# A change to a kernel

A Trainium2 kernel in raw Bass. Each change is traced through the code before it is run; then its result is given, and at the end why.

## The inputs

From the reference program:

~~~python
D_MODEL = 1024
BATCH = 1
SEQ = 256
DEPTH = 1
CHUNK = 64
N_MIXERS = 3
PLE_DIM = 256
D_FF = 4 * D_MODEL
NORM_EPS = 1e-6
SSM_GROUP = 16
SSM_GROUPS = D_MODEL // SSM_GROUP
SSM_STATE = 64
DT_MIN = 1e-3
DT_MAX = 1e-1
CONV_WIDTH = 3
FOX_HEAD_DIM = 64
FOX_HEADS = D_MODEL // FOX_HEAD_DIM
Q_BLOCK = 128
N_SSM_LAYERS = len(range(0, DEPTH, N_MIXERS))
N_CONV_LAYERS = len(range(1, DEPTH, N_MIXERS))
N_FOX_LAYERS = len(range(2, DEPTH, N_MIXERS))
DEPTH_2 = 2
GRID_W = 64
CTX_LEN = 256
HEAD_DIM = 64
BRANCH_WIDTH = D_MODEL // 2
FOURIER_GROUP_DIM = 64
FOURIER_GROUPS = BRANCH_WIDTH // FOURIER_GROUP_DIM
CONV_WIDTH_2 = BRANCH_WIDTH
CONV_KERNEL = 31
GQA_Q_HEADS = BRANCH_WIDTH // HEAD_DIM
GQA_GROUP = 4
GQA_KV_HEADS = GQA_Q_HEADS // GQA_GROUP
DIFF_QK_DIM = HEAD_DIM
DIFF_V_DIM = 2 * HEAD_DIM
DIFF_HEADS = BRANCH_WIDTH // DIFF_V_DIM
N_BRANCH = 4
FFN_HIDDEN = -(-8 * D_MODEL // (3 * 256)) * 256
ROPE_BASE = 10000.0
AXIS_ROT_DIM = HEAD_DIM // 2
EPS = 1e-6
def setup_inputs(seed=0):
    out = dict(first_inputs(seed))
    for name, value in second_inputs(seed + 1).items():
        if name != "x":
            out[name + "_2"] = value
    return out
def setup_inputs(seed=0):
    import zlib
    import numpy as np
    out = dict(_drawn_inputs(seed))
    spreads = {}
    factors = {'norm_ple': 8.0,
     'ssm_lam_re': 8.0,
     'ssm_lam_im': 2.874,
     'ssm_log_dt': 2.889,
     'ssm_b_re': 3.976,
     'ssm_b_im': 3.963,
     'ssm_c_re': 4.088,
     'ssm_c_im': 3.996,
     'norm_mix_2': 8.0,
     'conv_b_2': 8.0,
     'conv_ln_g_2': 8.0,
     'conv_ln_b_2': 8.0,
     'q_norm_2': 8.0,
     'k_norm_2': 8.0,
     'lam_q1_2': 4.267,
     'lam_k1_2': 3.067,
     'lam_q2_2': 3.862,
     'lam_k2_2': 5.504,
     'diff_norm_2': 8.0,
     'norm_ffn_2': 6.947,
     'final_norm_2': 2.908}
    for name, (base, spread) in spreads.items():
        noise = np.random.default_rng([zlib.crc32(name.encode()), seed]).standard_normal(out[name].shape)
        drawn = base * np.exp(spread * noise) if base else spread * noise
        out[name] = __import__('jax').numpy.asarray(drawn.astype(out[name].dtype))
    for name, factor in factors.items():
        out[name] = (out[name] * factor).astype(out[name].dtype)
    return out
~~~

## The kernel

This version passes the check below. Parts that the changes do not touch are left out, as marked.

~~~python
from contextlib import ExitStack, contextmanager
import numpy as np
import concourse.bass as bass
from concourse import mybir
F32 = mybir.dt.float32
F32R = mybir.dt.float32r
I32 = mybir.dt.int32
ALU = mybir.AluOpType
ACT = mybir.ActivationFunctionType
AX_X = mybir.AxisListType.X
P = 128
D = 1024
KD = D // P
# ... lines 14 to 18 left out
GROUPS, GH, STATE = 64, 16, 64
CH = 8
NCH = SEQ // CH
PAIRS = GROUPS // 2
# ... lines 23 to 31 left out
C_ID, C_DFT, C_DIM, C_ROPE, C_EYE, C_END = 0, 128, 1152, 1408, 1536, 1552
RING = 4
# ... lines 34 to 55 left out
class Tally:
    def __init__(self, eng, sem):
        self.eng, self.sem, self.n, self.it, self.per = eng, sem, 0, None, 0
    def add(self, ins):
        ins.then_inc(self.sem, 1)
        self.n += 1
        return ins
    def value(self):
        return self.n if self.it is None else self.it * self.per + self.n
    def wait(self):
        self.eng.wait_ge(self.sem, self.value())
    @contextmanager
    def loop(self, it, trips, per):
        start = self.n
        self.it, self.per = it, per
        yield
        assert self.n - start == per, (self.n - start, per)
        self.it, self.per, self.n = None, 0, start + trips * per
class Phase:
    def __init__(self, name, n, body, src, kts, cols, units=1):
        self.name, self.n, self.body, self.src, self.units = name, n, body, src, units
        self.kts, self.cols = kts, cols
def repeat(eng, trips, body, peel_first=False, peel_last=False):
# ... lines 79 to 88 left out
def build(nc, A, out):
    ctx = ExitStack()
    with ctx:
        base = [nc.sbuf_base]
        def at(name, shape, dt=F32, offset=None):
            off = base[0] if offset is None else offset
            off = (off + 31) // 32 * 32
            t = nc.alloc_sbuf_tensor_at(name, shape, dt, offset=off)
            size = 4
            for s in shape[1:]:
                size *= s
            if offset is None:
                base[0] = off + size
            return t, off, off + size
        def sb(name, shape, dt=F32):
            return at(name, shape, dt)[0]
        def sem(name):
            return ctx.enter_context(nc.semaphore(name))
        const = sb("const", [P, C_END])
        ones = sb("ones", [P, P])
# ... lines 109 to 111 left out
        sc = sb("sc", [P, KD, 2])
# ... lines 113 to 122 left out
        ident = const[:, C_ID:C_ID + P]
        gb = ctx.enter_context(nc.psum_tensor("gb", [P, 4, 512], F32))
        mb = ctx.enter_context(nc.psum_tensor("mb", [P, 4, 512], F32))
        def area(start, limit):
            o = [start]
            def take(name, shape, dt=F32):
                t, _, e = at(name, shape, dt, offset=o[0])
# ... lines 130 to 132 left out
            take.mark = o
# ... lines 134 to 138 left out
        lnat = part_a("lnat", [PAIRS, 4, P])
        sq32 = part_a("sq32", [NCH, D])
        part_b = area(arena0, arena0 + 20992)
        ksb = at("ksb", [GH, 32, P], F32, offset=part_b.mark[0])[0]
        F = part_b("F", [P, 2, 4, 2, CH, GH])
        tF = part_b("tF", [P, 8 * CH * GH])
        w1 = part_b("w1", [P, 4, 2, P])
        tE = part_b("tE", [P, 8 * (CH + 1) * GH])
        part_c = area(arena0 + 20992, arena0 + 32768)
        V = part_c("V", [P, NCH, 2, PAIRS])
        pwr = part_c("pwr", [P, CH, 2, PAIRS])
        tS = part_c("tS", [P, 3, 2, PAIRS])
        sst = part_c("sst", [NCH, 4, CH])
        part_d = area(arena0 + 32768, end)
        h32 = at("h32", [NCH, CH, D], F32, offset=part_d.mark[0])[0]
        E = part_d("E", [P, PAIRS, 2, CH + 1, GH])
        toep_at = part_d.mark[0]
        toep = part_d("toep", [P, GROUPS, P])
        hn = at("hn", [NCH, GROUPS, CH, GH], F32, offset=toep_at)[0]
        U = part_d("U", [P, GROUPS, NCH])
        s_at = part_d.mark[0]
        S = part_d("S", [P, NCH, 2, PAIRS])
        Bn = at("Bn", [P, 2, PAIRS, GH], F32, offset=s_at)[0]
        y_at = part_d.mark[0]
        ysb = part_d("ysb", [NCH, 2, CH, 8, GH])
        gainb = at("gainb", [NCH, D], F32, offset=y_at)[0]
        pw = part_d("pw", [P, CH + 1, 2, PAIRS])
# ... lines 166 to 171 stand in the diff
        part_m = area(arena1, end)
        th = part_m("th", [P, 2, 512])
        pr = part_m("pr", [P, 2, 512])
        diag = part_m("diag", [P, 4, P])
        sqr = part_m("sqr", [P, 4, 512])
        arena2 = part_m.mark[0]
# ... lines 178 to 184 left out
        assert cx_at >= part_p.mark[0]
# ... lines 186 to 189 left out
        cxnat = at("cxnat", [P, 2, D], F32, offset=cx_at)[0]
        PROBS = 6
        probs = at("probs", [P, PROBS, 512], F32, offset=arena1)[0]
        onat = at("onat", [P, 2, D], F32, offset=arena1)[0]
        sqr2 = over_pr("sqr2", [P, 4, 512])
        probt = at("probt", [P, 2, 512], F32, offset=arena1 + 12288)[0]
# ... lines 196 to 201 left out
        hid_at = part_2.mark[0]
        mix = part_2("mix", [P, KD, SEQ + CTX])
        lamv = at("lamv", [P, 4, 2 * 64], F32, offset=hid_at)[0]
        brh = part_2("brh", [P, 4, SEQ + CTX], F32R)
        brl = part_2("brl", [P, 4, SEQ + CTX], F32R)
        z_at = part_2.mark[0]
# ... lines 208 to 210 left out
        after_conv = z1.mark[0]
# ... lines 212 to 215 left out
        z2.mark[0] = after_conv
# ... lines 217 to 225 left out
        fhh = part_h("fhh", [P, FH, SEQ + CTX], F32R)
        fhl = part_h("fhl", [P, FH, SEQ + CTX], F32R)
        s_const = sem("const_loaded")
        s_nat = sem("naturals_loaded")
# ... lines 230 to 236 stand in the diff
        w_ready = sem("weights_lo_ready")
        mm_done = sem("half_block_multiplied")
        drained = [sem(f"unit_drained{i}") for i in range(2)]
        s_act = sem("act_step")
        s_dve = sem("dve_step")
        s_pool = sem("pool_step")
        s_ones = sem("ones_set")
# ... lines 244 to 258 left out
        s_E = sem("E_ready")
        s_ss = sem("squares_summed")
        s_h = sem("h_ready")
        s_U = sem("U_transposed")
# ... lines 263 to 268 stand in the diff
        s_Kd = sem("K_with_skip")
        s_T = sem("toeplitz_placed")
        s_T0 = sem("toeplitz_zeroed")
        s_Y = sem("Y_multiplied")
# ... lines 273 to 356 left out
        ada = [phase(f"ada{l}", 24, 4, lambda it, j, l=l: cols(wada[l], it * 1024 + j * 256), [KD] * 4, 256)
# ... lines 358 to 368 left out
        for l in range(LAYERS):
# ... lines 370 to 394 left out
            for half, (t0, nt, ns) in enumerate(((0, 12, (12,)), (12, 10, (8, 2)))):
# ... lines 396 to 402 left out
                q["f2", half] = phase(
                    f"ffn2_{l}{half}", 8, 4,
                    lambda it, j, t0=t0, nt=nt, f2v=f2v: f2v[:, t0:t0 + nt, bass.ds(it * 512 + j * P, P)],
                    [nt] * 4, P)
            L2.append(q)
        g0 = 0
        for p in phases:
            p.g0 = g0
            g0 += p.n
        ADA = p_glu.g0
        u0 = 0
        for p in phases[2:]:
            p.m0 = p.g0 - ADA
            p.u0 = u0
            u0 += p.n // p.units
        NBLK = g0
        kt_of = {}
        for p in phases:
            for i in range(p.n):
                kt_of[p.g0 + i] = p.kts[i % p.body]
        def rawv(slot, kt, ncol=256):
            return raw[:, slot, 0:kt * ncol].rearrange("p (k n) -> p k n", k=kt)
        def half_shape(p, j):
            return (p.kts[j], P) if p.cols == 256 else (p.kts[j] // 2, p.cols)
        def raw_half(p, j, h):
            kt, n = half_shape(p, j)
            r = rawv((p.g0 + j) % RING, p.kts[j], p.cols)
# ... lines 430 to 435 left out
        def load(sp, p, it):
            for j in range(p.body):
                g = p.g0 + j
                first = g + (it if isinstance(it, int) else 1) * p.body
# ... lines 440 to 446 stand in the diff
            if p.n > p.body:
                assert p.body % RING == 0
                eng.wait_ge(landed[g % RING], it * (p.body // RING * 16) + (g // RING + 1) * 16)
            else:
                eng.wait_ge(landed[g % RING], 16 * (g // RING + 1))
        block = ctx.enter_context(nc.Block())
        @block.sync
        def _(sp):
            sp.dma_start(const[:, :], A["consts"]).then_inc(s_const, 16)
# ... lines 456 to 464 left out
            sp.wait_ge(s_vz, 1)
            nd = 0
            for r, n, k in vec:
                sp.dma_start(vnat[r:r + k, 0, :], rows(n)).then_inc(s_nat, 16)
                nd += 1
            for l in range(LAYERS):
                sp.dma_start(vnat[0:TAPS * 4, 1 + l, :],
# ... lines 472 to 474 left out
            for n, k in vec3:
                sp.dma_start(vnat[r:r + k, 3, :], rows(n)).then_inc(s_nat, 16)
                r += k
                nd += 1
            sp.dma_start(lnat[:, 0, :], A["ssm_lam_re"][0].rearrange("(q g) p -> q (g p)", g=2)).then_inc(s_nat, 16)
            sp.dma_start(lnat[:, 1, :], A["ssm_lam_im"][0].rearrange("(q g) p -> q (g p)", g=2)).then_inc(s_nat, 16)
            sp.dma_start(lnat[:, 3, 0:2], A["ssm_log_dt"][0].rearrange("(q g) -> q g", g=2)).then_inc(s_nat, 16)
            nd += 3
            assert nd == NAT_SP
            for p in phases:
                if p.n // p.body >= 4:
                    repeat(sp, p.n // p.body, lambda it, p=p: load(sp, p, it), peel_first=(p is ada[0]))
                else:
                    for it in range(p.n // p.body):
                        load(sp, p, it)
            sp.wait_ge(s_out, 16 * 2)
# ... lines 491 to 500 left out
        def wait_drained(eng, p, it, j, more=0):
# ... lines 502 to 504 left out
        def it_min(it):
            return it if isinstance(it, int) else 0
# ... lines 507 to 515 left out
        def split_hi(act, g, h):
# ... lines 517 to 521 left out
            nc.scalar.copy(split_half(wh, p, j, h), raw_half(p, j, h)).then_inc(hi_ready, 1)
# ... lines 523 to 532 left out
        def gemm_act(act, p, evac, before=None):
            def turn(it):
                for j in range(p.body):
                    if before is not None:
                        before(it, j)
                    nxt = ahead(p, it, j)
                    if nxt is not None:
                        split_hi(act, nxt, 0)
                    evac(it, j)
                    if nxt is not None:
                        split_hi(act, nxt, 1)
# ... lines 544 to 584 left out
        def rsqrt(T1, ms, y, t, ib, total, scale, eps):
            def step(ins):
                T1.add(ins)
                T1.wait()
# ... lines 589 to 596 left out
        def rms_dve(dve, T1, n, dg, count, eps):
# ... lines 598 to 604 left out
            T1.wait()
            dve.sem_inc(s_dg, 1)
            dve.wait_ge(s_rb, n + 1)
        def squares(T1, ring, f, nf, ts, done=False):
# ... lines 609 to 611 left out
            T1.wait()
            ins = nc.vector.tensor_tensor(dst, xs, xs, ALU.mult)
            if f >= 2:
                T1.add(ins)
                T1.wait()
# ... lines 617 to 623 left out
        def operand_act(act, n, ring, shift=None):
            _, T, _ = NORMS[n]
            for k in range(KD):
                act.wait_ge(s_xn, op0[n] - KD + k + 1)
                if shift is None:
                    nc.scalar.copy(xh[:, k, 0:T], ring[:, k % 4, 0:T]).then_inc(s_xh, 1)
# ... lines 630 to 634 left out
        def norm_dve(dve, T1, n, gain, ring, dg, in_place=False, shift=None):
            _, T, _ = NORMS[n]
            rms_dve(dve, T1, n, dg, D, EPS)
            if in_place:
# ... lines 639 to 641 left out
                T1.wait()
# ... lines 643 to 684 left out
        def attend_pe(pe, l, kind):
            mine = items(l, kind)
            pe.wait_ge(s_qtc, TN[l, kind] + len(tlist(l, kind)))
            def scores(n):
                _, _, t, h, (k0, k1), c0 = ITEMS[n]
                for c in scores_of(n):
# ... lines 691 to 698 left out
                    nc.tensor.matmul(gb[:, c % 4, 0:k1 - k0], lhs, rhs, start=True, stop=True).then_inc(s_sm, 1)
# ... lines 700 to 733 left out
        def attend_act(act, l, kind):
# ... lines 735 to 745 left out
            def copies(n):
# ... lines 747 to 749 left out
                nc.scalar.copy(probt[:, n % 2, 0:nk(n)], mb[:, n % 2, 0:nk(n)]).then_inc(s_tc, 1)
# ... lines 751 to 755 left out
        def attend_dve(dve, D1, l, kind, o):
# ... lines 757 to 765 left out
            def difference(n):
# ... lines 767 to 769 left out
                D1.wait()
                D1.add(v.tensor_scalar(mx[:, 2, (c + 1) % 8:(c + 1) % 8 + 1], mx[:, 2, (c + 1) % 8:(c + 1) % 8 + 1],
                                       lamb[:, l:l + 1], None, ALU.mult))
                D1.wait()
                p0, p1 = probs[:, c % PROBS, 0:nk(n)], probs[:, (c + 1) % PROBS, 0:nk(n)]
                D1.add(v.tensor_scalar(p1, p1, mx[:, 2, (c + 1) % 8:(c + 1) % 8 + 1], None, ALU.mult))
                D1.wait()
                v.scalar_tensor_tensor(p0, p0, mx[:, 2, c % 8:c % 8 + 1], p1, ALU.mult, ALU.add).then_inc(s_wd, 1)
            def outs(n):
                _, _, t, h, _, c = ITEMS[n]
                if kind == "g":
                    D1.add(v.reciprocal(mx[:, 2, c % 8:c % 8 + 1], mx[:, 1, c % 8:c % 8 + 1]))
                    D1.wait()
# ... lines 783 to 920 left out
        def branch4(pe, l, b, before=None):
# ... lines 922 to 972 left out
        def ffn2_pe(pe, p, T):
            def turn(it):
                for j in range(p.body):
                    m, kt = p.m0 + j, p.kts[j]
                    wait_drained(pe, p, it, j)
                    o = unit_view(p, j, T)
                    for k in range(kt):
                        h, kk = divmod(k, kt // 2)
                        if kk == 0:
                            pe.wait_ge(w_ready, it * (2 * p.body) + (2 * m + h + 1))
                            H, L = split_half(wh, p, j, h), split_half(wl, p, j, h)
                        XH, XL = fhh[:, k, 0:T], fhl[:, k, 0:T]
                        nc.tensor.matmul(o, H[:, kk, :], XH, start=(k == 0), stop=False)
                        nc.tensor.matmul(o, H[:, kk, :], XL, start=False, stop=False)
                        ins = nc.tensor.matmul(o, L[:, kk, :], XH, start=False, stop=(k == kt - 1))
                        if kk == kt // 2 - 1:
                            ins.then_inc(mm_done, 1)
            repeat(pe, p.n // p.body, turn)
        def layer_act(act, l):
# ... lines 992 to 997 left out
            for s_ in range(nt // 2):
                i = s_ + 2 * l
                act.wait_ge(s_d1, i + 1)
                nc.scalar.copy(dft1[:, :, :], mb[:, :, :]).then_inc(s_d1c, 1)
# ... lines 1002 to 1004 left out
                for f in range(4):
                    nc.scalar.copy(brh[:, f, s_ * SEQ:(s_ + 1) * SEQ], mb[:, f, 0:SEQ]).then_inc(s_brh, 1)
# ... lines 1007 to 1015 left out
            for f in range(4):
                act.wait_ge(s_cs, 4 * l + f + 1)
                nc.scalar.copy(brh[:, f, 0:T], sqr2[:, f, 0:T]).then_inc(s_brh, 1)
# ... lines 1019 to 1032 left out
            for k in range(KD):
                nc.scalar.copy(xh[:, k, 0:T], mix[:, k, 0:T]).then_inc(s_mh, 1)
# ... lines 1035 to 1043 left out
        def ffn1_act(act, l, half, i, T):
# ... lines 1045 to 1059 left out
            for it in range(trips):
                for j in range(p.body):
                    nxt = ahead(p, it, j)
# ... lines 1063 to 1067 left out
        def back_act(act, l, b):
            T = layer_T(l)
            act.wait_ge(s_ott, 2 * l + b - 1)
            for f in range(4):
# ... lines 1072 to 1074 left out
                else:
                    nc.scalar.copy(brh[:, f, 0:T], src).then_inc(s_brh, 1)
        def layer_dve(dve, D1, l):
# ... lines 1078 to 1081 left out
            def step(ins):
                D1.add(ins)
                D1.wait()
# ... lines 1085 to 1102 left out
            D1.wait()
            def taps(k0, k1):
                for k in range(k0, k1):
                    for f in range(4):
# ... lines 1107 to 1112 left out
                        else:
                            dve.wait_ge(s_dve, D1.n - 3)
# ... lines 1115 to 1140 left out
            D1.wait()
            dve.sem_inc(s_cy, 1)
# ... lines 1143 to 1161 left out
            def head_norm(t_, w, ntk, gain):
# ... lines 1163 to 1169 left out
                D1.wait()
# ... lines 1171 to 1178 left out
                D1.wait()
            def rotate(t_, w):
# ... lines 1181 to 1193 left out
                D1.wait()
            def meanwhile(b, steps, share):
# ... lines 1196 to 1199 left out
                D1.wait()
                dve.sem_inc(s_qn, 1)
# ... lines 1202 to 1211 left out
            dve.sem_inc(s_oh, 1)
# ... lines 1213 to 1219 left out
            dve.sem_inc(s_qv, 1)
# ... lines 1221 to 1228 left out
            D1.wait()
# ... lines 1230 to 1234 left out
            D1.wait()
            dve.sem_inc(s_oh, 1)
            back_dve(dve, l, 3)
            branch_dve(3)
            D1.wait()
            dve.sem_inc(s_mx, 1)
# ... lines 1241 to 1264 left out
            for half in range(2):
                for i in range(1 + half):
                    p, f0 = q["f1", half, i], ffn_pair0(l, half, i)
                    t0 = 4 * 2 * i if half else 0
                    for it in range(p.n // p.body):
                        for j in range(0, p.body, 2):
# ... lines 1271 to 1278 left out
                            dve.sem_inc(drained[unit(p, j + 1)[0]], 1)
                            dve.sem_inc(s_fp, 1)
# ... lines 1281 to 1285 left out
            D1.wait()
            dve.sem_inc(s_res, 1)
# ... lines 1288 to 1300 left out
        def _(act):
# ... lines 1302 to 1309 left out
            act.dma_start(gainb[:, :], A["norm_mix"][0, :].partition_broadcast(NCH)).then_inc(s_bd, 16)
            act.dma_start(Db, A["ssm_d"][0].rearrange("(k g h) -> k g h", k=4, h=GH)
                          .partition_broadcast(GH)).then_inc(s_bd, 16)
# ... lines 1313 to 1316 left out
            nc.scalar.copy(sm[:, 0:3, :], mb[:, 1, 0:96].rearrange("p (a q) -> p a q", a=3)).then_inc(s_params, 1)
            act.wait_ge(s_params, 1)
            A1.add(nc.scalar.activation(sm[:, 3, :], sm[:, 2, :], ACT.Exp))
            A1.wait()
            act.sem_inc(s_dt, 1)
            nc.scalar.copy(vecs[:, :], mb[:, 0, :]).then_inc(s_params, 1)
            nc.scalar.copy(Ct[:, 0, :, :], mb[:, 2, :].rearrange("p (q h) -> p q h", h=GH)).then_inc(s_params, 1)
            nc.scalar.mul(Ct[:, 1, :, :], mb[:, 3, :].rearrange("p (q h) -> p q h", h=GH), -1.0).then_inc(s_params, 1)
            act.wait_ge(s_params, 4)
            A1.add(nc.scalar.activation(sc[:, :, 0:1], vecs[:, V_C:V_C + 8].rearrange("p (k o) -> p k o", o=1),
                                        ACT.Tanh, scale=0.5))
            A1.add(nc.scalar.activation(sc[:, :, 1:2], vecs[:, V_CC:V_CC + 8].rearrange("p (k o) -> p k o", o=1),
# ... lines 1329 to 1333 left out
            A1.wait()
            act.sem_inc(s_sin, 1)
            act.wait_ge(s_h32, 16)
            for j in range(CH):
                if j:
                    A1.wait()
                A1.add(nc.scalar.activation(sq32[:, :], h32[:, j, :], ACT.Square, accum_out=sst[:, 0, j:j + 1]))
            A1.wait()
            act.sem_inc(s_ss, 1)
            act.wait_ge(s_xt, 1)
            nc.scalar.copy(x[:, :, 0:SEQ], gb[:, :, :].rearrange("p b (k t) -> p (b k) t", k=2)).then_inc(s_x1, 1)
            act.wait_ge(s_pw, 1)
            for j in range(CH):
# ... lines 1347 to 1359 stand in the diff
                act.wait_ge(s_w1t, q + 1)
                if q >= 4:
# ... lines 1362 to 1369 stand in the diff
            act.wait_ge(s_T0, 1)
            for r in range(8):
                act.wait_ge(s_K, r + 1)
                if r == 4:
                    act.wait_ge(s_T, 16 * CH)
                g0_ = 8 * (r % 4)
                nc.scalar.copy(ksb[:, g0_:g0_ + 8, :].rearrange("p (g b) m -> p g b m", b=2),
# ... lines 1377 to 1390 stand in the diff
                    act.wait_ge(s_xl, d - 1)
                nc.scalar.copy(gl[:, d % 2, 0, :], yview(d)).then_inc(s_y, 1)
                nc.scalar.activation(gl[:, d % 2, 1, :], yview(d), ACT.Square).then_inc(s_y2, 1)
            def gelu_b(d):
# ... lines 1395 to 1398 left out
                nc.scalar.copy(xh[:, d, 0:SEQ], gl[:, d % 2, 3, :]).then_inc(s_xh, 1)
            for d in range(KD):
# ... lines 1401 to 1403 left out
                for b in range(2):
                    nc.scalar.copy(ysb[:, d % 2, :, b::2, :].rearrange("p j g h -> p g j h"),
                                   mb[0:NCH, 2 * (d % 2) + b, :].rearrange("p (g j h) -> p g j h", j=CH, h=GH))\
# ... lines 1407 to 1419 left out
            def relu(it, j):
# ... lines 1421 to 1424 left out
                nc.scalar.copy(hidh[:, bass.ds(it * 8 + 2 * j, 2), :], two(pr, j % 2, SEQ)).then_inc(s_rq, 1)
# ... lines 1426 to 1428 left out
            nc.scalar.copy(pth[:, :, :], mb[:, 3, :].rearrange("p (k t) -> p k t", k=2)).then_inc(s_ph, 1)
# ... lines 1430 to 1433 left out
            nc.scalar.copy(x[:, :, SEQ:SEQ + CTX], gb[:, :, :].rearrange("p b (k t) -> p (b k) t", k=2))\
# ... lines 1435 to 1447 left out
            for a in range(2):
                act.wait_ge(s_ot, a + 1)
                nc.scalar.copy(onat[:, a, :], mb[:, 2 * a:2 * a + 2, :].rearrange("p b n -> p (b n)")).then_inc(s_oc, 1)
# ... lines 1451 to 1453 left out
        def _(pool):
            nc.gpsimd.memset(vnat[:, :, :], 0.0).then_inc(s_vz, 1)
            nc.gpsimd.memset(ones[:, :], 1.0).then_inc(s_ones, 1)
            P1 = Tally(pool, s_pool)
# ... lines 1458 to 1461 left out
            for r in range(8):
                q = slice(4 * r, 4 * r + 4)
                pj = [pwr[:, :, ri, q].rearrange("p j q -> p q j").unsqueeze(3).to_broadcast([P, 4, CH, GH])
                      for ri in range(2)]
                bh = [Bb[:, ri, q, :].unsqueeze(2).to_broadcast([P, 4, CH, GH]) for ri in range(2)]
                tmp = tF[:, 0:4 * CH * GH].rearrange("p (q j h) -> p q j h", q=4, h=GH)
                if r >= 2:
                    pool.wait_ge(s_w1t, 4 * (r - 1))
                for ri, op in ((0, ALU.subtract), (1, ALU.add)):
                    Fr = F[:, r % 2, :, ri, :, :]
                    P1.add(nc.gpsimd.tensor_tensor(Fr, pj[0], bh[ri], ALU.mult))
                    P1.add(nc.gpsimd.tensor_tensor(tmp, pj[1], bh[1 - ri], ALU.mult))
                    P1.wait()
                    ins = nc.gpsimd.tensor_tensor(Fr, Fr, tmp, op)
                    if ri == 0:
                        P1.add(ins)
                        P1.wait()
                ins.then_inc(s_F, 1)
# ... lines 1480 to 1485 stand in the diff
                        m = p.m0 + j
                        for h in range(2):
                            pool.wait_ge(hi_ready, it * (2 * p.body) + (2 * m + h + 1))
                            nc.gpsimd.tensor_tensor(split_half(wl, p, j, h), raw_half(p, j, h),
                                                    split_half(wh, p, j, h).bitcast(F32), ALU.subtract)\
                                .then_inc(w_ready, 1)
                repeat(pool, p.n // p.body, turn)
        def gemm_pe(pe, p, T, X, need=None):
            def turn(it):
                for j in range(p.body):
                    m = p.m0 + j
                    kb = j % p.units
                    kt = p.kts[j]
                    if kb == 0:
                        wait_drained(pe, p, it, j)
                    g = gview(p, j, T)
                    for b in range(2):
                        pe.wait_ge(w_ready, it * (2 * p.body) + (2 * m + b + 1))
                        H, L = split_half(wh, p, j, b), split_half(wl, p, j, b)
                        for k in range(kt):
                            if need is not None and b == 0:
                                need(it, j, k)
                            XH, XL = X(j, kb * kt + k)
                            st, sp_ = kb == 0 and k == 0, kb == p.units - 1 and k == kt - 1
                            nc.tensor.matmul(g[:, b, :], H[:, k, :], XH, start=st, stop=False)
                            nc.tensor.matmul(g[:, b, :], H[:, k, :], XL, start=False, stop=False)
                            ins = nc.tensor.matmul(g[:, b, :], L[:, k, :], XH, start=False, stop=sp_)
                        ins.then_inc(mm_done, 1)
            repeat(pe, p.n // p.body, turn, peel_first=True)
# ... lines 1515 to 1520 stand in the diff
                    if a < 2 else None
            pe.wait_ge(s_ldt, 1)
            nc.tensor.transpose(mb[:, 1, 64:96], lnat[:, 2, :], ident[0:PAIRS, 0:PAIRS])
            for a in range(4):
                nc.tensor.transpose(mb[:, 0, a * P:a * P + P], vnat[:, a, :], ident)
            pe.wait_ge(s_cnat, 16 * 16)
            for ri in range(2):
                for r in range(4):
                    ins = nc.tensor.transpose(mb[:, 2 + ri, r * P:r * P + P], cnat[:, ri, r, :], ident)
            ins.then_inc(s_pt, 1)
            pe.wait_ge(s_xnat, 16)
            for k in range(KD):
                for a in range(2):
# ... lines 1534 to 1561 stand in the diff
                ins = nc.tensor.transpose(mb[:, g // 16, (g % 16) * NCH:(g % 16) * NCH + NCH],
                                          hn[:, g, :, :], ident[0:NCH, 0:NCH])
            ins.then_inc(s_U, 1)
            def w1_transposes(q):
# ... lines 1566 to 1569 left out
                for ri in range(2):
                    ins = nc.tensor.transpose(gb[:, 1 + q % 2, ri * P:ri * P + P],
                                              F[:, (q // 4) % 2, q % 4, ri, :, :], ident)
                ins.then_inc(s_w1t, 1)
            def v_products(q):
                pe.wait_ge(s_w1, q + 1)
                for ri in range(2):
                    for g in range(2):
                        c = (q % 8) * 64 + ri * 32
                        ins = nc.tensor.matmul(mb[64 * g:64 * g + 64, q // 8, c:c + NCH],
                                               w1[:, q % 4, ri, 64 * g:64 * g + 64], U[:, 2 * q + g, :],
                                               start=True, stop=True)
                ins.then_inc(s_w1u, 1)
            pe.wait_ge(s_Uc, 1)
            for q in range(PAIRS + 1):
                if q < PAIRS:
# ... lines 1586 to 1593 stand in the diff
                    pe.wait_ge(s_E, r // 2 + 1)
                if r >= 2:
                    pe.wait_ge(s_Kc, r - 1)
                for gg in range(8):
                    g = 8 * r + gg
                    q, h = g // 2, slice(64 * (g % 2), 64 * (g % 2) + 64)
                    o = mb[0:GH, 2 * (r % 2) + gg % 2, (gg // 2) * P:(gg // 2) * P + P]
# ... lines 1601 to 1611 stand in the diff
            def y_products(d):
                if d >= 2:
                    pe.wait_ge(s_Yc, 2 * (d - 1))
                for gg in range(8):
                    g = 8 * d + gg
                    q, h = g // 2, slice(64 * (g % 2), 64 * (g % 2) + 64)
                    o = mb[0:NCH, 2 * (d % 2) + gg % 2, (gg // 2) * P:(gg // 2) * P + P]
                    nc.tensor.matmul(o, U[:, g, :], toep[:, g, :], start=True, stop=False)
                    nc.tensor.matmul(o, S[h, :, 0, q], E[h, q, 0, 1:CH + 1, :], start=False, stop=False)
                    ins = nc.tensor.matmul(o, S[h, :, 1, q], E[h, q, 1, 1:CH + 1, :], start=False, stop=True)
                ins.then_inc(s_Y, 1)
            def y_transposes(d):
# ... lines 1624 to 1627 left out
                for j in range(CH):
                    ins = nc.tensor.transpose(o[:, :, j], ysb[:, d % 2, j, :, :], ident[0:NCH, 0:NCH])
# ... lines 1630 to 1637 left out
            def operand(n):
                def need(it, j, k):
                    if j == 0 and it_min(it) == 0 and isinstance(it, int):
# ... lines 1641 to 1645 left out
            def hidden(it, j, k):
                if k == 0 and isinstance(it, int):
# ... lines 1648 to 1650 left out
            for k in range(2):
                for a in range(2):
                    ins = nc.tensor.transpose(mb[:, 3, k * 256 + a * P:k * 256 + a * P + P],
                                              pnat[:, a, k * P:k * P + P], ident)
# ... lines 1655 to 1682 left out
        def _(dve):
            D1 = Tally(dve, s_dve)
            v = nc.vector
            def step(ins):
                D1.add(ins)
                D1.wait()
# ... lines 1689 to 1696 left out
            v.tensor_copy(lnat[:, 2, :].rearrange("p (g s) -> p g s", g=2),
                          lnat[:, 3, 0:2].unsqueeze(2).to_broadcast([PAIRS, 2, STATE])).then_inc(s_ldt, 1)
# ... lines 1699 to 1705 left out
            turn = 2 * np.pi
# ... lines 1707 to 1714 left out
            dve.sem_inc(s_ang, 1)
# ... lines 1716 to 1720 left out
            dve.sem_inc(s_sc, 1)
# ... lines 1722 to 1733 left out
            dve.sem_inc(s_pw, 1)
# ... lines 1735 to 1751 left out
            cf = [sm[:, k, :].unsqueeze(2).to_broadcast([P, PAIRS, GH]) for k in (15, 17)]
            tmp = tE[:, 0:PAIRS * GH].rearrange("p (q h) -> p q h", h=GH)
            cmul(Bb[:, 0, :, :], Bb[:, 1, :, :], Bn[:, 0, :, :], Bn[:, 1, :, :], cf[0], cf[1], tmp)
            dve.sem_inc(s_Bb, 1)
            rsqrt(D1, sst[:, 1, :], sst[:, 2, :], sst[:, 3, :], sst[:, 0, :], sst[:, 0, :], 1.0 / D, EPS)
            for j in range(CH):
                D1.add(v.scalar_tensor_tensor(hn[:, :, j, :], h32[:, j, :].rearrange("p (g h) -> p g h", h=GH),
                                              sst[:, 2, j:j + 1], gainb[:, :].rearrange("p (g h) -> p g h", h=GH),
                                              ALU.mult, ALU.mult))
            D1.wait()
            dve.sem_inc(s_h, 1)
            dve.wait_ge(s_params, 4)
            for r in range(4):
                q = slice(8 * r, 8 * r + 8)
                pj = [pw[:, :, ri, q].rearrange("p j q -> p q j").unsqueeze(3).to_broadcast([P, 8, CH + 1, GH])
                      for ri in range(2)]
                ch = [Ct[:, ri, q, :].unsqueeze(2).to_broadcast([P, 8, CH + 1, GH]) for ri in range(2)]
                tmp = tE[:, :].rearrange("p (q j h) -> p q j h", q=8, h=GH)
# ... lines 1770 to 1773 left out
                dve.sem_inc(s_E, 1)
            step(v.tensor_tensor(Db, Db, const[0:GH, C_EYE:C_END].unsqueeze(1).unsqueeze(1)
                                 .to_broadcast([GH, 4, 16, GH]), ALU.mult))
            D1.add(v.tensor_copy(tS[:, 0, :, :], pw[:, CH, 0, :].unsqueeze(1).to_broadcast([P, 2, PAIRS])))
# ... lines 1778 to 1798 stand in the diff
                                       vecs[:, V_BADA + 48 * l:V_BADA + 48 * l + 48].unsqueeze(2)
                                       .to_broadcast([P, 48, 2]), ALU.add))
            D1.wait()
            dve.sem_inc(s_mod, 1)
# ... lines 1803 to 1818 left out
            def gated_residual(p, T):
                trips = p.n // p.body
                def turn(it):
                    for j in range(0, p.body, 2):
                        s = (j // 2) % 2
                        wait_drained(dve, p, it, j, 1)
                        step(v.tensor_scalar(two(pr, s, T), two(th, s, T), 0.5, 0.5, ALU.mult, ALU.add))
                        multiplied(dve, p, it, j + 1)
                        b, n, per = unit(p, j + 1)
                        v.tensor_tensor(two(pr, s, T), two(pr, s, T), gview(p, j + 1, T), ALU.mult)\
                            .then_inc(drained[b], 1)
                        wait_drained(dve, p, it, j + 1, 1)
                        f = it * p.body + j
                        D1.add(v.tensor_tensor(x[:, f:f + 2, 0:T], x[:, f:f + 2, 0:T], two(pr, s, T), ALU.add))
                        squares(D1, sqr, f, 2, slice(0, T), done=(f + 2 == KD))
                for it in range(trips):
                    turn(it)
                D1.wait()
                dve.sem_inc(s_res, 1)
# ... lines 1838 to 1858 left out
            dve.sem_inc(s_res, 1)
# ... lines 1860 to 1865 left out
            dve.sem_inc(s_res, 1)
# ... lines 1867 to 1876 left out
            dve.sem_inc(s_lm, 1)
# ... lines 1878 to 1883 left out
            D1.wait()
# ... lines 1885 to 1887 left out
            dve.sem_inc(s_res, 1)
# ... lines 1889 to 1907 left out
~~~

## The check

Each version is built for the chip and then run in the instruction-level simulator with its race detector on. The run must end, and the outputs must be finite and agree with the reference within bounds. A version can fail by a data race, a semaphore race, a deadlock, NaN or inf, wrong values, a read of memory that it has not written, or a refusal by the build. The simulator fills memory that was never written with NaN and refuses most reads of bytes that still belong to an earlier tile. The race detector takes semaphore waits and drains, with what follows from them, as order. Queue order serves between TensorE's matmuls and transposes, except in the row-tile case below; on another engine it does not order a compute instruction's write after an earlier compute instruction's read, whatever the distance. It also counts as data races, when nothing orders them, two engines on one PSUM bank and 32-partition quadrant, reads included; two matmuls from different row tiles of one tiling mode into one bank and quadrant; and two Pool instructions in which different Q7 cores both read or both write the same 16 partitions, the cores being counted from each operand's start partition. A wait on an engine's compute instruction covers its earlier compute instructions. Most reads of SBUF or PSUM bytes last written under another tensor's name are refused, padding included.

## Change 1, to the kernel above

~~~diff
--- before.py
+++ after.py
@@ -166,6 +166,7 @@
         Bb = part_d("Bb", [P, 2, PAIRS, GH])
         Ct = part_d("Ct", [P, 2, PAIRS, GH])
         sm = part_d("sm", [P, 24, PAIRS])
+        adac = at("adac", [P, 2, 2, 256], F32, offset=part_d.mark[0])[0]
         gl = part_d("gl", [P, 2, 4, SEQ])
         adat = part_d("adat", [2, 2, 256])
         Db = x[0:GH, 0:4, SEQ:SEQ + 256].rearrange("p k (g h) -> p k g h", h=GH)
@@ -230,7 +231,9 @@
         s_h32 = sem("x_by_chunk_loaded")
         s_bd = sem("b_and_broadcasts_loaded")
         landed = [sem(f"landed{i}") for i in range(RING)]
-        ada_used = sem("ada_block_used")
+        ada_pe = sem("ada_block_multiplied")
+        ada_dve = sem("ada_block_summed")
+        s_dr = sem("ada_sums_reduced")
         s_ac = sem("ada_block_copied")
         s_at = sem("ada_block_transposed")
         hi_ready = sem("weights_hi_ready")
@@ -263,6 +266,7 @@
         s_Uc = sem("U_copied")
         s_V = sem("V_multiplied")
         s_Vc = sem("V_copied")
+        s_sk = sem("scan_constants_ready")
         s_S = sem("states_ready")
         s_K = sem("K_multiplied")
         s_Kc = sem("K_copied")
@@ -440,7 +444,7 @@
                 if first >= ADA + RING:
                     sp.wait_ge(w_ready, it * (2 * p.body) + 2 * (g - RING - ADA + 1))
                 elif first >= RING:
-                    sp.wait_ge(ada_used, it * p.body + (g - RING + 1))
+                    sp.wait_ge(ada_dve if j % 2 else ada_pe, it * 2 + ((g - RING) // 2 + 1))
                 sp.dma_start(rawv(g % RING, p.kts[j], p.cols), p.src(it, j)).then_inc(landed[g % RING], 16)
         def has_landed(eng, p, it, j):
             g = p.g0 + j
@@ -1347,13 +1351,13 @@
                 A1.add(nc.scalar.copy(pwr[:, j, :, :], pw[:, CH - 1 - j, :, :]))
             A1.wait()
             act.sem_inc(s_pwr, 1)
-            def ada_copy(it, c):
-                act.wait_ge(ada_used, it * 4 + (c + 1))
-                if c + it_min(it) >= 2:
-                    act.wait_ge(s_at, it * 4 + (c - 1))
-                nc.scalar.copy(adat[:, c % 2, :], gb[0:2, 3, 0:256]).then_inc(s_ac, 1)
-            for j in range(4):
-                ada_copy(0, j)
+            def ada_copy(it, t):
+                act.wait_ge(ada_pe, it * 2 + (t + 1))
+                if t >= 2:
+                    act.wait_ge(s_at, it * 2 + (t - 1))
+                nc.scalar.copy(adat[:, t % 2, :], gb[0:2, 3, 0:256]).then_inc(s_ac, 1)
+            for t in range(3):
+                ada_copy(0, t)
             act.wait_ge(s_U, 1)
             nc.scalar.copy(U[:, :, :], mb[:, :, :].rearrange("p b (g c) -> p (b g) c", c=NCH)).then_inc(s_Uc, 1)
             for q in range(PAIRS):
@@ -1362,8 +1366,8 @@
                     act.wait_ge(s_w1u, q - 3)
                 nc.scalar.copy(w1[:, q % 4, :, :], gb[:, 1 + q % 2, 0:256].rearrange("p (r m) -> p r m", r=2))\
                     .then_inc(s_w1, 1)
-                if q % 2:
-                    ada_copy(0, 4 + q // 2)
+                if q % 4 == 3 and q >= 16:
+                    ada_copy(0, 3 + (q - 16) // 4)
             act.wait_ge(s_w1u, PAIRS)
             nc.scalar.copy(V[:, :, :, :].rearrange("p c r q -> p q r c"),
                            mb[:, :, :].rearrange("p b (q r c) -> p (b q) r c", r=2, c=NCH)).then_inc(s_Vc, 1)
@@ -1377,14 +1381,15 @@
                                mb[0:GH, 2 * (r % 2):2 * (r % 2) + 2, :].rearrange("p b (g m) -> p g b m", m=P))\
                     .then_inc(s_Kc, 1)
                 if r % 4 == 3:
-                    act.wait_ge(s_Kd, r + 1)
+                    act.wait_ge(s_Kd, r // 4 + 1)
                     for ji in range(CH):
                         act.dma_start(toep[GH * ji:GH * ji + GH, 32 * (r // 4):32 * (r // 4) + 32, GH * ji:P],
                                       ksb[:, :, 0:P - GH * ji]).then_inc(s_T, 16)
-                ada_copy(0, 20 + r)
-            with act.Fori(1, 6) as it:
-                for j in range(4):
-                    ada_copy(it, 24 + j)
+                if r < 5:
+                    ada_copy(0, 7 + r)
+            with act.Fori(0, 6) as it:
+                for h in range(2):
+                    ada_copy(it, 12 + h)
             def gelu_a(d):
                 act.wait_ge(s_Yt, d + 1)
                 if d >= 2:
@@ -1480,6 +1485,23 @@
                 pool.wait_ge(s_F, r + 1)
             pool.wait_ge(s_U, 1)
             nc.gpsimd.memset(toep[:, :, :], 0.0).then_inc(s_T0, 1)
+            pool.wait_ge(s_sk, 1)
+            pool.wait_ge(s_Vc, 1)
+            g = nc.gpsimd
+            def last_step():
+                pool.wait_ge(s_Vc, 1)
+                P1.wait()
+            with pool.Fori(0, NCH - 1) as c, P1.loop(c, NCH - 1, 5):
+                cur, nxt = S[:, bass.ds(c, 1), :, :], S[:, bass.ds(c + 1, 1), :, :]
+                P1.add(g.tensor_tensor(tS[:, 2:3, 0, :], cur[:, :, 1, :], tS[:, 1:2, 0, :], ALU.mult))
+                P1.add(g.tensor_tensor(tS[:, 2:3, 1, :], cur[:, :, 0, :], tS[:, 1:2, 1, :], ALU.mult))
+                P1.add(g.tensor_tensor(nxt, cur, tS[:, 0:1, :, :], ALU.mult))
+                last_step()
+                P1.add(g.tensor_tensor(nxt, nxt, V[:, bass.ds(c, 1), :, :], ALU.add))
+                last_step()
+                P1.add(g.tensor_tensor(nxt, nxt, tS[:, 2:3, :, :], ALU.add))
+                last_step()
+            pool.sem_inc(s_S, 1)
             for p in phases[2:]:
                 def turn(it, p=p):
                     for j in range(p.body):
@@ -1515,6 +1537,7 @@
         @block.tensor
         def _(pe):
             pe.wait_ge(s_const, 16)
+            pe.wait_ge(s_ones, 1)
             pe.wait_ge(s_nat, 16 * NAT_SP)
             for a in range(3):
                 nc.tensor.transpose(mb[:, 1, 32 * a:32 * a + 32], lnat[:, a, :], ident[0:PAIRS, 0:PAIRS]) \
@@ -1534,28 +1557,40 @@
                     ins = nc.tensor.transpose(gb[:, k // 2, (k % 2) * 256 + a * P:(k % 2) * 256 + a * P + P],
                                               xnat[:, a, k * P:k * P + P], ident)
             ins.then_inc(s_xt, 1)
-            def ada_transposes(it, c):
-                pe.wait_ge(s_ac, it * 4 + (c + 1))
+            def ada_transposes(it, t):
+                pe.wait_ge(s_ac, it * 2 + (t + 1))
                 for b in range(2):
-                    ins = nc.tensor.matmul(gb[:, 0, bass.ds(it * 16 + (4 * c + 2 * b), 2)],
-                                              adat[:, c % 2, b * P:b * P + P], ident[0:2, 0:2], start=True, stop=True)
-                ins.then_inc(s_at, 1)
-            def ada_block(l, it, j):
-                p, c = ada[l], 24 * l + j
+                    nc_ = nc.tensor.matmul(gb[:, 0, bass.ds(it * 16 + (8 * t + 2 * b), 2)],
+                                           adat[:, t % 2, b * P:b * P + P], ident[0:2, 0:2], start=True, stop=True)
+                nc_.then_inc(s_at, 1)
+            def ada_reduce(it, t):
+                pe.wait_ge(ada_dve, it * 2 + (t + 1))
+                for b in range(2):
+                    for s in range(2):
+                        ins = nc.tensor.matmul(gb[:, 0, bass.ds(it * 16 + (8 * t + 4 + 2 * b + s), 1)],
+                                               adac[:, t % 2, s, b * P:b * P + P], ones[:, 0:1],
+                                               start=True, stop=True)
+                ins.then_inc(s_dr, 1)
+            def ada_pair(l, it, h):
+                p, t, j = ada[l], 12 * l + h, 2 * h
                 has_landed(pe, p, it, j)
-                if c + it_min(it):
-                    pe.wait_ge(s_ac, it * 4 + c)
+                if t + it_min(it):
+                    pe.wait_ge(s_ac, it * 2 + t)
                 W = rawv((p.g0 + j) % RING, KD)
                 for k in range(KD):
                     ins = nc.tensor.matmul(gb[0:2, 3, 0:256], sc[:, k, :], W[:, k, :],
                                            start=(k == 0), stop=(k == KD - 1))
-                ins.then_inc(ada_used, 1)
-                if c + it_min(it):
-                    ada_transposes(it, c - 1)
+                ins.then_inc(ada_pe, 1)
+                if t + it_min(it):
+                    ada_transposes(it, t - 1)
+                if isinstance(it, int) and 2 * it + t == 3:
+                    ada_reduce(0, 0)
+                if not isinstance(it, int) or 2 * it + t >= 3:
+                    ada_reduce(it, t - 2)
             pe.wait_ge(s_sc, 1)
             pe.wait_ge(s_x1, 1)
-            for j in range(4):
-                ada_block(0, 0, j)
+            for t in range(3):
+                ada_pair(0, t // 2, t % 2)
             pe.wait_ge(s_h, 1)
             pe.wait_ge(s_params, 4)
             for g in range(GROUPS):
@@ -1586,8 +1621,9 @@
                     w1_transposes(q)
                 if q:
                     v_products(q - 1)
-                if q % 2 and q < PAIRS:
-                    ada_block(0, 1 + q // 8, (q // 2) % 4)
+                if q % 4 == 3 and 16 <= q < PAIRS:
+                    t = 3 + (q - 16) // 4
+                    ada_pair(0, t // 2, t % 2)
             pe.wait_ge(s_Vc, 1)
             for r in range(8):
                 if r % 2 == 0:
@@ -1601,11 +1637,14 @@
                     nc.tensor.matmul(o, Bb[h, 0, q, :], E[h, q, 0, 0:CH, :], start=True, stop=False)
                     ins = nc.tensor.matmul(o, Bb[h, 1, q, :], E[h, q, 1, 0:CH, :], start=False, stop=True)
                 ins.then_inc(s_K, 1)
-                ada_block(*((0, 5, r) if r < 4 else (1, 0, r - 4)))
-            with pe.Fori(1, 6) as it:
-                for j in range(4):
-                    ada_block(1, it, j)
-            ada_transposes(0, 47)
+                if r < 5:
+                    ada_pair(0, (7 + r) // 2, (7 + r) % 2)
+            with pe.Fori(0, 6) as it:
+                for h in range(2):
+                    ada_pair(1, it, h)
+            ada_transposes(0, 23)
+            ada_reduce(0, 22)
+            ada_reduce(0, 23)
             pe.wait_ge(s_S, 1)
             pe.wait_ge(s_T, 16 * CH * 2)
             pe.wait_ge(s_Kc, 8)
@@ -1778,21 +1817,40 @@
             D1.add(v.tensor_scalar(tS[:, 1, 0, :], pw[:, CH, 1, :], -1.0, None, ALU.mult))
             D1.add(v.tensor_copy(tS[:, 1, 1, :], pw[:, CH, 1, :]))
             step(v.memset(S[:, 0, :, :], 0.0))
-            dve.wait_ge(s_Vc, 1)
-            with dve.Fori(0, NCH - 1) as c, D1.loop(c, NCH - 1, 5):
-                cur, nxt = S[:, bass.ds(c, 1), :, :], S[:, bass.ds(c + 1, 1), :, :]
-                D1.add(v.tensor_tensor(tS[:, 2:3, 0, :], cur[:, :, 1, :], tS[:, 1:2, 0, :], ALU.mult))
-                D1.add(v.tensor_tensor(tS[:, 2:3, 1, :], cur[:, :, 0, :], tS[:, 1:2, 1, :], ALU.mult))
-                step(v.tensor_tensor(nxt, cur, tS[:, 0:1, :, :], ALU.mult))
-                step(v.tensor_tensor(nxt, nxt, V[:, bass.ds(c, 1), :, :], ALU.add))
-                step(v.tensor_tensor(nxt, nxt, tS[:, 2:3, :, :], ALU.add))
-            dve.sem_inc(s_S, 1)
-            for r in range(8):
-                dve.wait_ge(s_Kc, r + 1)
-                g0_ = 8 * (r % 4)
-                v.tensor_tensor(ksb[:, g0_:g0_ + 8, 0:GH], ksb[:, g0_:g0_ + 8, 0:GH],
-                                Db[:, r // 2, 8 * (r % 2):8 * (r % 2) + 8, :], ALU.add).then_inc(s_Kd, 1)
-            dve.wait_ge(s_at, 48)
+            dve.sem_inc(s_sk, 1)
+            def ada_sums(l):
+                p = ada[l]
+                def turn(it, off=0):
+                    for h in range(2):
+                        t, j = 12 * l + 2 * off + h, 2 * h + 1
+                        g = p.g0 + j + 4 * off
+                        dve.wait_ge(landed[g % RING], it * 16 + (g // RING + 1) * 16)
+                        if t >= 2:
+                            dve.wait_ge(s_dr, it * 2 + (t - 1))
+                        W = rawv((p.g0 + j) % RING, KD)
+                        for k in range(KD):
+                            for s in range(2):
+                                a, w, c = adac[:, t % 2, s, :], W[:, k, :], sc[:, k, s:s + 1]
+                                if k == 0:
+                                    D1.add(v.tensor_scalar(a, w, c, None, ALU.mult))
+                                    continue
+                                dve.wait_ge(s_dve, D1.value() - 1)
+                                ins = v.scalar_tensor_tensor(a, w, c, a, ALU.mult, ALU.add)
+                                if k < KD - 1 or s == 0:
+                                    D1.add(ins)
+                        ins.then_inc(ada_dve, 1)
+                turn(0)
+                with dve.Fori(0, 5) as it, D1.loop(it, 5, 4 * KD - 2):
+                    turn(it, 1)
+            ada_sums(0)
+            for r in range(2):
+                dve.wait_ge(s_Kc, 4 * r + 4)
+                v.tensor_tensor(ksb[:, :, 0:GH].rearrange("p (a g) h -> p a g h", a=2),
+                                ksb[:, :, 0:GH].rearrange("p (a g) h -> p a g h", a=2),
+                                Db[:, 2 * r:2 * r + 2, :, :], ALU.add).then_inc(s_Kd, 1)
+            ada_sums(1)
+            dve.wait_ge(s_at, 24)
+            dve.wait_ge(s_dr, 24)
             for l in range(LAYERS):
                 D1.add(v.tensor_tensor(mod[:, l, :, :],
                                        gb[:, 0, 96 * l:96 * l + 96].rearrange("p (c s) -> p c s", s=2),
~~~

### Trace

1. Inventory, in diff order.
 - `adac` [P,2,2,256] F32, 4096 bytes, placed at the offset where `gl` (8192 bytes) then starts.
 - `ada_used` is replaced by `ada_pe`, `ada_dve` and `s_dr`; `s_sk` is added.
 - `load` waits on `ada_dve` for odd j and `ada_pe` for even j.
 - ACT's `ada_copy(it, t)` now goes by pairs: 3 calls, then q = 19, 23, 27, 31, then r < 5, then a Fori of 6 × 2. The `s_Kd` target becomes `r // 4 + 1`.
 - Pool takes over the scan of `S` from DVE.
 - PE waits `s_ones` and gains `ada_reduce` and `ada_pair`; PSUM `gb` banks 0 and 3.
 - DVE gains `ada_sums`, and the `ksb` add shrinks from eight instructions to two, placed between `ada_sums(0)` and `ada_sums(1)`.

2. Does `adac` clash with `gl`? `gl` is written by ACT in `gelu_a` after `act.wait_ge(s_Yt, d + 1)`. PE raises that after `ada_reduce(0, 23)`, the last reader of `adac`, and that reduce waited on `ada_dve`, so DVE's writes are covered too. Each half of `adac` is first written by the k == 0 `tensor_scalar`, which does not read it. The overlay is clean.

3. Loads. For ada0, it = 1: j = 0 gives 2 + (-2 + 1) = 1 on `ada_pe`; j = 1 gives 2 + (-2 + 1) = 1 on `ada_dve`; j = 2 and 3 give 2. Each is the pair that used the slot's previous block. For ada1, j = 0, g = 24: it*2 + 11, and block 20 belongs to pair 10, the 11th. For g = 48 and 49 the value is 23, pair 22. Slot reuse is ordered for PE readers (even blocks) and for DVE readers (odd blocks).

4. Columns of `gb` bank 0. Pair T's even block fills 8T + 2b (+s), and its odd block fills 8T + 4 + 2b + s. T = 23 ends at column 191, which is within the 192 read by the two `mod` additions. Every matmul there has start=True and stop=True. A start clears the bank's written bits but not its data, as the Trainium skill's PSUM page says, and nothing accumulates across these matmuls. The values would be placed properly.

5. DVE counts. Per pair: 2 adds at k = 0, 12 for k = 1..6, 1 for k = 7 s = 0, which is 15. Two pairs give 30 = `4 * KD - 2`, so the Tally assert holds. At k = 1, s = 0 the wait is value - 1, which is the k = 0 s = 0 write. At k = 7, s = 1 it is the k = 6 s = 1 write. Each accumulate waits on its own predecessor. The operands are fp32 in SBUF with a [P,1] scalar from `sc`, which is legal for the engine.

6. Pool scan. `pool.wait_ge(s_sk, 1)` covers the `tS` constants and the memset of S[0]; `s_Vc` covers V. There are five P1 adds per trip, matching the 5 given. `last_step` waits after the third, fourth and fifth instructions, so the later reads of `nxt` and of tS[2], and the next trip's overwrite of tS[2], are ordered. All operands start at partition 0. The scan runs before Pool's weight splits, and `s_Vc` comes from ACT after its q loop, which needs nothing from those splits.

7. Pair numbering on PE and ACT. PE: T = 0..2, then 3..6 at q = 19, 23, 27, 31, then 7..11 at r = 0..4, then 12..23. ACT makes the same 24 copies. At q = 19 PE runs pair 3, and `ada_reduce` for 0 and for 1 needs `ada_dve` >= 2. DVE reaches `ada_sums(0)` after its E products, and no printed line between waits on anything later on PE. Pairs 3 to 10 are therefore not blocked by the printed order.

8. Reduce counts. Pair 3 issues reduces 0 and 1, and each later pair T issues reduce T-2. After pair T, `s_dr` = T-1. So `s_dr` reaches 9 at pair 10 (r = 3) and 10 only at pair 11 (r = 4).

9. Last trip of `ada_sums(0)`: Fori it = 4, h = 1, t = 3, global T = 11. `dve.wait_ge(s_dr, it * 2 + (t - 1))` gives 8 + 2 = 10. This protects adac[:, 1], last read by reduce 9. DVE thus cannot finish `ada_sums(0)` until PE has passed into pair 11. Question: can PE get there?

10. PE at r = 4 calls `ada_pair(0, 5, 1)`: t = 1, it = 5, so before any matmul it runs `pe.wait_ge(s_ac, it * 2 + t)` = 11. It then would reach `ada_reduce(5, -1)`, which needs `ada_dve` >= 10 and would supply the tenth `s_dr`. The eleventh `s_ac` is ACT's copy of pair 10, `ada_copy(0, 7 + r)` with r = 3.

11. ACT at r = 3: it waits `s_K` >= 4, copies into `ksb` (`s_Kc` = 4), then, since `r % 4 == 3`, executes `act.wait_ge(s_Kd, r // 4 + 1)` = 1. Only after that and its eight DMA issues does it reach `if r < 5: ada_copy(0, 7 + r)`. Copies so far are pairs 0..9, so `s_ac` = 10.

12. Who raises `s_Kd`? Only DVE's `ksb` addition, `.then_inc(s_Kd, 1)`, which stands after `ada_sums(0)`. The removed code added after every `s_Kc`, with no `s_dr` wait in front. Now DVE must first pass T = 11.
 The circle: DVE waits `s_dr` >= 10, from PE pair 11. PE waits `s_ac` >= 11, from ACT's pair-10 copy. ACT waits `s_Kd` >= 1, from DVE after `ada_sums(0)`.
 Timing cannot break it, because each engine's instruction stream is in order and each semaphore has a single producer in the printed lines.

13. Could PE's K products escape it? At r = 4, `pe.wait_ge(s_Kc, r - 1)` = 3 is met and the K matmuls run, but `ada_pair` follows them with `s_ac` at 10. SP has loaded block 22 (`ada_pe` >= 10 is met after pair 9), so landing is not the obstacle. The chain holds.

14. Remaining places. `ada_sums(1)` opens with T = 12 needing `s_dr` >= 11, from pair 12, whose own waits, besides the one for its block to land, are `s_ac` >= 12 and `ada_dve` >= 11; that part would be acyclic. The two-way `ksb` add waits on `s_Kc` 4 and 8, so its data would be in place.

15. Weighing. No unordered access or illegal operand was found before r = 3. The three-engine wait cycle of step 12 occurs on every schedule, with SP, Pool and the later phases then starving behind it. The forecast is a hang: `s_dr` stays at 9, `s_ac` at 10 and `s_Kd` at 0.

Verdict before the run: it deadlocks (chance of passing: 3 in 100).

### Result

The version deadlocked.

~~~text
DeadlockException: Deadlock detected!
simulate(): machine quiescent with 43 timeline(s) still parked — deadlock:
  core 0 I-17375: parked on SemWait { wait: SyncWait { sync_type: semaphore, id: 110, ant_name: Some("ada_sums_reduced"), wait_mode: sem_ge_reg, wait_value: None, wait_reg: Some("DVE_tmp_17372") }, receive_overhead_ns: 7 }
  core 0 I-21087: parked on SemWait { wait: SyncWait { sync_type: semaphore, id: 108, ant_name: Some("ada_block_multiplied"), wait_mode: sem_ge_reg, wait_value: None, wait_reg: Some("SP_tmp_219") }, receive_overhead_ns: 0 }
  core 0 I-3759: parked on SemWait { wait: SyncWait { sync_type: semaphore, id: 113, ant_name: Some("weights_hi_ready"), wait_mode: sem_ge_reg, wait_value: None, wait_reg: Some("Pool_tmp_3756") }, receive_overhead_ns: 35 }
  core 0 I-5412: parked on SemWait { wait: SyncWait { sync_type: semaphore, id: 111, ant_name: Some("ada_block_copied"), wait_mode: sem_ge_imm, wait_value: Some(11), wait_reg: None }, receive_overhead_ns: 29 }
[cut]
~~~

## Trying a fix

Steps 9 to 12 found it: DVE's register wait on `ada_sums_reduced` is the tenth `s_dr`, and `ada_block_copied` at 11 is PE's pair-11 wait. Copying pair 10 needs only `ada_pe`, so moving `ada_copy` ahead of the `s_Kd` wait cuts the circle and keeps the batched addition.

~~~diff
--- before.py
+++ after.py
@@ -1381,4 +1381,6 @@
                                mb[0:GH, 2 * (r % 2):2 * (r % 2) + 2, :].rearrange("p b (g m) -> p g b m", m=P))\
                     .then_inc(s_Kc, 1)
+                if r < 5:
+                    ada_copy(0, 7 + r)
                 if r % 4 == 3:
                     act.wait_ge(s_Kd, r // 4 + 1)
@@ -1386,6 +1388,4 @@
                         act.dma_start(toep[GH * ji:GH * ji + GH, 32 * (r // 4):32 * (r // 4) + 32, GH * ji:P],
                                       ksb[:, :, 0:P - GH * ji]).then_inc(s_T, 16)
-                if r < 5:
-                    ada_copy(0, 7 + r)
             with act.Fori(0, 6) as it:
                 for h in range(2):
~~~

At r = 3 PE issues pair 10 without `s_Kd`, so ACT raises `s_ac` to 11. PE's pair 11 then supplies the tenth `s_dr`, DVE ends `ada_sums(0)`, and `s_Kd` follows. The count of copies and their order stay the same. At r = 7 the second `s_Kd` needs only `s_Kc` at 8, already raised. The remaining risk is an earlier tenant of the bytes of `adac` in left-out lines, or another hazard in code the hang kept from running. Chance of passing: 82 in 100.

The patched version passed the check.

The run confirms that moving `ada_copy(0, 7 + r)` ahead of the `s_Kd` wait lets every engine finish; the patched version was not run on a chip. It cures the circle and adds no wait. The copy of pair 10 does not need `ada_pe` alone, as the try put it: `ada_copy` also waits for `s_at` at 9, which PE raises while it runs pair 9, so that wait is no part of the circle. ACT now waits for PE's pair 10 before it starts the first eight `toep` DMAs at r = 3, so those no longer go out ahead of that copy. The paired sums, the Pool scan and the two `ksb` additions all stay. The left-out tenants of the bytes of `adac`, which the forecast named as a risk, caused no failure.

## Why change 1 failed

Each engine runs its stream in order and each of these semaphores has one producer in the printed lines, so a circle of waits stands on every schedule; that rule comes from the code. The starting kernel also copied after the `s_Kd` wait, but there DVE's addition waited only on `s_Kc` and on no reduction. A chip would hang too; the Trainium skill's hang page names unsatisfiable semaphore waits as a usual cause. That was not run.

The trace in hindsight. The forecast of a hang was right, and steps 9 to 12 decided it. Recounted: 3 + 4 + 3 = 10 copies before r = 3; `s_dr` is 9 after pair 10; the Tally is 15 per pair, 30 per trip; the last column is 191. The parked SP agrees with step 13: block 22 loads after pair 9, and the next even block it lacks is 26, which needs `ada_pe` at 12. Pool, parked on `weights_hi_ready`, had already left the scan of step 6, so the scan did not hang. Step 2 rests partly on the left-out body of `y_transposes`. Step 14's view that `ada_sums(1)` is acyclic is borne out by the patched version, which leaves those lines alone and passes.

To carry over. When a change puts a new wait ahead of an existing semaphore increment, follow that wait through every engine back to the increment's consumer, and check that the consumer does not hold back, behind its own wait, something the chain needs.
